# Transformer block with mLSTM, sparse attention and a 32-expert feed-forward layer

A Trainium2 kernel in Tile, and a series of changes to it. Each change is traced through the code, then its result is given.

The kernel streams weights through `wtile()` buffers in a list of `steps`; each step loads on SP, splits a weight into a rounded part and a remainder and multiplies on PE into PSUM banks, and the last step of a pass evacuates through its `after` function. Between the steps, generators such as `th_mlstm`, `th_cmp` and `th_att` advance by one `yield` at a time and fill the other engines with recurrence and attention work. `merge_pass` gates two projections by `gm` and adds them, and `wout_pass` multiplies the sum by `w_out`. The expert part walks the list `chunks`: `fetch` loads up and down weights into a ring of 14 tiles, 8, 3 and 3 in three pools, and `fetch_more` advances it by `state["done"]`. The framework derives semaphores from tile accesses, so a read waits for the earlier writes to the same tile.

## The inputs

The reference program's inputs, by name, type and shape:

~~~text
x: float32 [1, 256, 1024]
c: float32 [1, 1024]
ada_w: float32 [1, 1024, 6144]
ada_b: float32 [1, 6144]
norm1_g: float32 [1, 1024]
w_in: float32 [1, 1024, 4384]
b_in: float32 [1, 4384]
cmp_pe_k: float32 [1, 32, 64]
cmp_w1_k: float32 [1, 32, 64, 128]
cmp_w2_k: float32 [1, 128, 64]
cmp_pe_v: float32 [1, 32, 64]
cmp_w1_v: float32 [1, 32, 64, 128]
cmp_w2_v: float32 [1, 128, 64]
ml_conv_w: float32 [1, 4, 512]
ml_conv_b: float32 [1, 512]
ml_wq: float32 [1, 4, 128, 128]
ml_wk: float32 [1, 4, 128, 128]
ml_wv: float32 [1, 4, 128, 128]
ml_f_bias: float32 [1, 4]
ml_norm_g: float32 [1, 512]
proj_a: float32 [1, 512, 1024]
proj_b: float32 [1, 512, 1024]
w_out: float32 [1, 1024, 1024]
norm2_g: float32 [1, 1024]
router_w: float32 [1, 1024, 32]
router_b: float32 [1, 32]
exp_w_up: float32 [1, 32, 1024, 2048]
exp_b_up: float32 [1, 32, 2048]
exp_w_down: float32 [1, 32, 1024, 1024]
exp_b_down: float32 [1, 32, 1024]
final_g: float32 [1024]
~~~

## The kernel

This version passes the check below. Parts that the changes do not touch are left out, as marked.

~~~python
from contextlib import ExitStack
import concourse.bass as bass
import concourse.tile as tile
from concourse import mybir
from concourse._compat import with_exitstack
F32 = mybir.dt.float32
F32R = mybir.dt.float32r
I32 = mybir.dt.int32
AF = mybir.ActivationFunctionType
OP = mybir.AluOpType
AX = mybir.AxisListType
PSUM = bass.MemoryType.PSUM
D = 1024
S = 256
NE = 32
KT = 8
SLOTS = 64
BIG = 1e32
NEG = -1e30
FMIN = -3.4028234663852886e38
NA, NB, NC = 8, 3, 3
FETCH = (2, 3, 4, 5, 6, 7, 8, 9, 10, 11, 12)
PW = 5
LOOK = 1
ML_RATE = 1
ADA0 = 1
DIRECT = 0
ADA_POOL = ()
POOL_SPLIT = {0, 1, 2, *range(5, 60, 6)}
@with_exitstack
def block_kernel(ctx, tc, x, c, ada_w, ada_b, norm1_g, w_in, b_in, cmp_pe_k, cmp_w1_k, cmp_w2_k,
# ... lines 32 to 35 left out
    PE, DVE, ACT, POOL, SP = nc.tensor, nc.vector, nc.scalar, nc.gpsimd, nc.sync
    START = {e.engine for e in (ACT, DVE, SP, PE)}
    def mm(o, a, b, start, stop):
        PE.matmul(o, a, b, start=start, stop=stop, skip_group_check=True)
    def mm3(o, r, l, xh, xl, first, last):
        mm(o, r, xh, first, False)
        mm(o, l, xh, False, False)
        mm(o, r, xl, False, last)
    def bcast_row(src, n):
        return bass.AP(tensor=src.tensor, offset=src.offset, ap=[[0, 128], [1, n]])
    def f32(ap):
        return ap.bitcast(F32)
    def hi_lo(src, hi, lo):
        ACT.activation(hi, src, AF.Copy)
        DVE.tensor_tensor(lo, src, f32(hi), op=OP.subtract)
    keep = ctx.enter_context(tc.tile_pool(name="keep", bufs=1))
    dram = ctx.enter_context(tc.tile_pool(name="dram", bufs=1, space=bass.MemoryType.DRAM))
    early, wide = ExitStack(), ExitStack()
    mid = wide.enter_context(tc.tile_pool(name="mid", bufs=1))
    mixed = ExitStack()
    mid2 = mixed.enter_context(tc.tile_pool(name="mid2", bufs=1))
    mix = ExitStack()
    prol = mix.enter_context(tc.tile_pool(name="prol", bufs=1, side="right"))
    banks = early.enter_context(tc.tile_pool(name="banks", bufs=1, space=PSUM))
    def bank(tag, bufs):
        return banks.tile([128, 512], F32, name="ps" + tag, tag=tag, bufs=bufs)
    def bank_f():
        return bank("f", 2)
    def bank_a():
        return bank("a", 4)
    def bank_o():
        return bank("o", 1)
    def bank_m():
        return bank("m", 1)
    def rsqrt(ss, mul, eps, name):
        n = ss.shape[1]
        v = keep.tile([128, n], F32, name=name + "v")
        y = keep.tile([128, n], F32, name=name + "y")
        t = keep.tile([128, n], F32, name=name + "t")
# ... lines 75 to 82 left out
    xn = keep.tile([128, 2, D], F32, name="xn", tag="x8")
    raw = prol.tile([128, 4, 128], F32, name="raw", tag="vt")
# ... lines 85 to 88 left out
    jp = prol.tile([128, 256], F32, name="jp")
# ... lines 90 to 94 left out
    def rows_of(r0, n, src):
        row_loads.append((rows[r0:r0 + n, :], src))
# ... lines 97 to 109 left out
    def load_rows(n):
        for dst, src in row_loads[:n]:
            ACT.dma_start(dst, src)
        del row_loads[:n]
    ident = keep.tile([128, 128], F32, name="ident")
    DVE.tensor_scalar(ident, jp[:, :128], 0.0, None, op0=OP.is_equal)
    ones = keep.tile([128, 128], F32, name="ones")
    DVE.memset(ones, 1.0)
    def wtile():
        return mid.tile([128, 1024], F32, name="w", tag="w", bufs=PW)
    mod = mid.tile([128, 4, 2, 2], F32, name="mod")
    ab = mid.tile([128, 8], F32, name="ab")
    sc = mid.tile([128, 8], F32, name="sc")
    sg8 = mid.tile([128, 8], F32, name="sg8")
    ss1 = mid.tile([128, 2], F32, name="ss1")
    col = mid.tile([128, 192], F32, name="col")
    xps = []
    def conditioning():
        tp = bank_m()
        PE.transpose(tp[:, 0:8], c8, ident[:8, :8])
        ACT.activation(sg8, tp[:, 0:8], AF.Sigmoid)
        DVE.tensor_tensor(sc, sg8, tp[:, 0:8], op=OP.mult)
    def norm_sums():
        for h in range(2):
            sq = mid.tile([128, D], F32, name="sq", tag="gain2")
            ACT.activation(sq, xn[:, h, :], AF.Square, accum_out=ss1[:, h:h + 1])
# ... lines 136 to 147 left out
    def columns(src, r0, r1, c0):
        tp = bank_o()
        PE.transpose(tp[:, 0:r1], src[:r1], ident[:r1, :r1])
        ACT.activation(col[:, c0 + r0:c0 + r1], tp[:, r0:r1], AF.Copy)
    accs, last_w = {}, {}
    spare = mid2.tile([128, 4, 1024], F32, name="spare", tag="gm")
    def ada_quarter(b):
        acc = accs[b] = mid.tile([128, 2, 256], F32, name="aacc", tag=("gate1", "shift2")[b % 2])
        for j in range(4):
# ... lines 157 to 160 left out
            else:
                w = mid.tile([128, 1024], F32, name="wada", tag="wada", bufs=2)
# ... lines 163 to 187 left out
    def rows_T(b):
        hTs = []
        for kt in (b * 2, b * 2 + 1):
            src = xps[kt // 2][:, (kt % 2) * 256:(kt % 2) * 256 + 256]
            hT = mid.tile([128, S], F32, name="hT", tag="hT", bufs=3)
# ... lines 193 to 199 left out
    hh = keep.tile([128, KT, S], F32R, name="hh", tag="h8")
    hl = mid.tile([128, KT, S], F32R, name="hl", tag="l8")
    trix = keep.tile([128, 128], F32, name="trix")
    POOL.tensor_scalar(trix, jp[:, :128], 0.0, None, op0=OP.is_gt)
    tri = prol.tile([128, 128], F32, name="tri")
    POOL.tensor_scalar(tri, jp[:, :128], 0.0, None, op0=OP.is_ge)
    sel = prol.tile([128, 128], F32, name="sel")
    POOL.tensor_copy(sel, ident[:, 127:128].to_broadcast([128, 128]))
    cmask = prol.tile([128, 128], F32, name="cmask")
    POOL.tensor_scalar(cmask, trix, NEG, None, op0=OP.mult)
    neg0 = prol.tile([128, 128], F32, name="neg0")
    POOL.tensor_scalar(neg0, trix, -BIG, None, op0=OP.mult)
    POOL.tensor_tensor(neg0, neg0, jp[:, :128], op=OP.add)
    neg1 = prol.tile([128, 256], F32, name="neg1")
# ... lines 214 to 217 left out
    cv = prol.tile([128, 2, 15], F32, name="cv")
    POOL.iota(cv, pattern=[[-128, 2], [16, 15]], base=0, channel_multiplier=-1,
              allow_small_or_imprecise_dtypes=True)
    cm01 = prol.tile([128, 2, 15], F32, name="cm01")
    POOL.tensor_scalar(cm01, cv, -31.0, None, op0=OP.is_le)
    cneg = prol.tile([128, 2, 15], F32, name="cneg")
    POOL.tensor_scalar(cneg, cm01, -1.0, -NEG, op0=OP.add, op1=OP.mult)
    POOL.tensor_scalar(cv, cv, 15.5, None, op0=OP.add)
    cbias = prol.tile([128, 2, 8, 15], F32, name="cbias")
    for h in range(8):
        cs = prol.tile([128, 2, 15], F32, name="cs", tag="cs", bufs=2)
        POOL.tensor_scalar(cs, cv, 2.0 ** -(h + 1), None, op0=OP.mult)
        POOL.tensor_tensor(cbias[:, :, h, :], cs, cneg, op=OP.add)
    pc = prol.tile([128, 2, 4, 2, 32], F32, name="pc")
    POOL.memset(pc, 0.0)
    fold = prol.tile([128, 32], F32, name="fold")
    POOL.tensor_tensor(fold, ident[:, 0:32], ident[:, 32:64], op=OP.add)
    for g in range(2, 4):
        POOL.tensor_tensor(fold, fold, ident[:, g * 32:(g + 1) * 32], op=OP.add)
    vcb = prol.tile([128, 2, 128], F32, name="vcb")
    POOL.memset(vcb, 0.0)
    steps = []
    def load_cols(c0, n=512):
        def load(w, j):
            SP.dma_start(w.rearrange("p (a n) -> p a n", a=2),
                         w_in[0, j * 256:(j + 1) * 256, c0:c0 + n].rearrange("(a p) n -> p a n", p=128))
        return load
    def load_k(w, j):
        wv = w.rearrange("p (a n) -> p a n", a=2)
        for (d0, c0, n) in ((0, 512, 384), (384, 1024, 128)):
            SP.dma_start(wv[:, :, d0:d0 + n],
                         w_in[0, j * 256:(j + 1) * 256, c0:c0 + n].rearrange("(a p) n -> p a n", p=128))
    def split_all(w, r, l):
        ACT.activation(r, w, AF.Copy)
        (POOL if at["split"] in POOL_SPLIT else DVE).tensor_tensor(l, w, f32(r), op=OP.subtract)
    def split_q(w, r, l):
        for a in range(2):
            cs = slice(a * 512, (a + 1) * 512)
            wi = w[:, cs].rearrange("p (g c d) -> p g c d", g=2, c=4)
            ro = r[:, cs].rearrange("p (c g d) -> p g c d", g=2, c=4)
            lo = l[:, cs].rearrange("p (c g d) -> p g c d", g=2, c=4)
            ACT.activation(ro, wi, AF.Copy)
            DVE.tensor_tensor(lo, wi, f32(ro), op=OP.subtract)
    def pass_T(load, evac, split=split_all):
        ps = []
        def prod(j):
            def f(r, l):
                if j == 0:
                    ps.extend([bank_f(), bank_f()])
                for a in range(2):
                    kt = j * 2 + a
                    for i in range(4):
                        cs = slice(a * 512 + i * 128, a * 512 + (i + 1) * 128)
                        mm3(ps[i // 2][:, (i % 2) * 256:(i % 2) * 256 + 256], r[:, cs], l[:, cs],
                            hh[:, kt, :], hl[:, kt, :], kt == 0 and i % 2 == 0, kt == 7)
                    if a == 0:
                        yield
            return f
        for j in range(4):
            steps.append(dict(load=lambda w, j=j: load(w, j), split=split, prod=prod(j),
                              after=(lambda: evac([ps[i // 2][:, (i % 2) * 256:(i % 2) * 256 + 256]
                                                   for i in range(4)])) if j == 3 else None))
    xm = mid2.tile([128, 4, 3 + S], F32, name="xm", tag="xm")
    DVE.memset(xm[:, :, 0:3], 0.0)
    sgo = mid2.tile([128, 4, S], F32, name="sgo")
    qT = prol.tile([128, 4, S], F32, name="qT")
    kvT = prol.tile([128, 4, S], F32, name="kvT")
    tok = prol.tile([128, 2, 288], F32, name="tok")
    bq = mid.tile([128, 4], F32, name="bq")
    tokb = prol.tile([128, 288], F32, name="tokb", tag="hn")
# ... lines 288 to 290 left out
    fb = prol.tile([128, 4], F32, name="fb")
    POOL.dma_start(fb, bcast_row(ml_f_bias[0], 4))
    bg = prol.tile([128, 2, 24], F32, name="bg")
    def evac_x(ps):
        for i, p in enumerate(ps):
            ACT.activation(xm[:, i, 3:], p, AF.Identity, bias=col[:, R_X + i:R_X + i + 1])
    def evac_o(ps):
        for i, p in enumerate(ps):
            ACT.activation(sgo[:, i, :], p, AF.Sigmoid, bias=col[:, R_O + i:R_O + i + 1])
    def evac_q(ps):
        for i, p in enumerate(ps):
            ACT.activation(qT[:, i, :], p, AF.Identity, bias=bq[:, i:i + 1], scale=0.125)
    def evac_k(ps):
        for i, p in enumerate(ps):
            b = R_KV + (0, 1, 2, 4)[i]
            ACT.activation(kvT[:, i, :], p, AF.Identity, bias=col[:, b:b + 1])
    def evac_g(gi):
        def f(ps):
            for i, p in enumerate(ps):
                n = gi * 4 + i
                ACT.activation(gm[:, n, :], p, AF.Identity, bias=col[:, R_G + n:R_G + n + 1])
        return f
    def pass_tok():
        ps = []
        groups = ((0, 3), (3, 3), (6, 2))
        def load(w, gi):
            k0, nk = groups[gi]
            wv = w[:, 0:nk * 288].rearrange("p (k n) -> p k n", k=nk)
            for d0, c0, n in ((0, 896, 128), (128, 1152, 152), (280, 2328, 8)):
                SP.dma_start(wv[:, :, d0:d0 + n],
                             w_in[0, k0 * 128:(k0 + nk) * 128, c0:c0 + n].rearrange("(k p) n -> p k n", p=128))
        def split(nk):
            def f(w, r, l):
                split_all(w[:, 0:nk * 288], r[:, 0:nk * 288], l[:, 0:nk * 288])
            return f
        def prod(gi):
            def f(r, l):
                if gi == 0:
                    ps.extend([bank_f(), bank_f()])
                k0, nk = groups[gi]
                for k in range(nk):
                    kt = k0 + k
                    cs = slice(k * 288, (k + 1) * 288)
                    for h in range(2):
                        t = slice(h * 128, (h + 1) * 128)
                        o = ps[h][:, 0:288]
                        mm(o, hh[:, kt, t], r[:, cs], kt == 0, False)
                        mm(o, hl[:, kt, t], r[:, cs], False, False)
                        mm(o, hh[:, kt, t], l[:, cs], False, kt == 7)
                    if k == 0:
                        yield
            return f
        def evac():
            for h in range(2):
                DVE.tensor_tensor(tok[:, h, :], ps[h][:, 0:288], tokb, op=OP.add)
            ACT.activation(bg, tok[:, :, 256:280], AF.Sigmoid)
        for gi in range(3):
            steps.append(dict(load=lambda w, gi=gi: load(w, gi), split=split(groups[gi][1]), prod=prod(gi),
                              after=evac if gi == 2 else None))
    pass_T(load_cols(1304), evac_x)
    pass_tok()
# ... lines 352 to 354 left out
    for gi in range(4):
        pass_T(load_cols(2336 + gi * 512), evac_g(gi))
    n_in = len(steps)
    mh, ml, oh, ol, yh, yl, xo = {}, {}, {}, {}, {}, {}, {}
    def merge_pass(dp):
        ps = []
        def load(w, b):
            cs = slice(dp * 256, (dp + 1) * 256)
            wv = w.rearrange("p (c n) -> p c n", c=4)
            if b == 0:
                for g in range(2):
                    SP.dma_start(wv[g * 64:(g + 1) * 64],
                                 proj_a[0, g * 256:(g + 1) * 256, cs].rearrange("(c d) n -> d c n", d=64))
            else:
                SP.dma_start(wv, proj_b[0, :, cs].rearrange("(c p) n -> p c n", p=128))
        def prod(b):
            def f(r, l):
                if b == 0:
                    ps.extend([bank_f(), bank_f()])
                    gv = gm.rearrange("p (b c) t -> p b c t", b=2)[:, :, dp * 2:dp * 2 + 2, :]
                    ACT.activation(gv, gv, AF.Sigmoid)
                xh, xl = ((oh[0], ol[0]), (yh[0], yl[0]))[b]
                for d in range(2):
                    for i in range(4):
                        cs = slice(i * 256 + d * 128, i * 256 + d * 128 + 128)
                        mm3(ps[d][:, b * 256:(b + 1) * 256], r[:, cs], l[:, cs], xh[:, i, :], xl[:, i, :],
                            b == 0 and i == 0, i == 3)
                    if d == 0:
                        yield
            return f
        def evac():
            for d in range(2):
                dc = dp * 2 + d
                t = mid.tile([128, 2, S], F32, name="mt2", tag="mt2", bufs=2)
                DVE.tensor_tensor(t, ps[d].rearrange("p (b t) -> p b t", b=2), gm[:, dc:16:8, :], op=OP.mult)
                t2 = mid.tile([128, S], F32, name="mt3", tag="hT", bufs=3)
                DVE.tensor_tensor(t2, t[:, 0], t[:, 1], op=OP.add)
                hi_lo(t2, mh[0][:, dc, :], ml[0][:, dc, :])
        for b in range(2):
            steps.append(dict(load=lambda w, b=b: load(w, b), split=split_all, prod=prod(b),
                              after=evac if b == 1 else None))
    def wout_pass(n, evac):
        def load(w, b):
            SP.dma_start(w.rearrange("p (c n) -> p c n", c=4),
                         w_out[0, b * 512:(b + 1) * 512, n * 256:(n + 1) * 256].rearrange("(c p) n -> p c n", p=128))
        def prod(b):
            def f(r, l):
                if b == 0:
                    xo[n] = bank_f()
                for i in range(4):
                    kt = b * 4 + i
                    cs = slice(i * 256, (i + 1) * 256)
                    for h in range(2):
                        t = slice(h * 128, (h + 1) * 128)
                        o = xo[n][:, h * 256:(h + 1) * 256]
                        mm(o, mh[0][:, kt, t], r[:, cs], kt == 0 and h == 0, False)
                        mm(o, mh[0][:, kt, t], l[:, cs], False, False)
                        mm(o, ml[0][:, kt, t], r[:, cs], False, kt == 7)
                    if i == 1:
                        yield
            return f
        for b in range(2):
            steps.append(dict(load=lambda w, b=b: load(w, b), split=split_all, prod=prod(b),
                              after=(lambda: evac(n)) if b == 1 else None))
    at = {"load": 0, "split": 0, "prod": 0}
    wbuf, rl = {}, {}
    def s_load():
        k = at["load"]
        if k < len(steps):
            wbuf[k] = wtile()
            steps[k]["load"](wbuf[k])
            at["load"] += 1
    def s_split(to=None):
        k = at["split"]
        if k < len(steps):
            while at["load"] <= min(k + PW - 1 if to is None else to, len(steps) - 1):
                s_load()
            w = wbuf.pop(k)
            r = mid.tile([128, 1024], F32R, name="r", tag="r", bufs=LOOK + 1)
            l = mid.tile([128, 1024], F32R, name="l", tag="l", bufs=LOOK + 1)
# ... lines 435 to 437 left out
    def s_prod(between=None):
        k = at["prod"]
        g = steps[k]["prod"](*rl.pop(k))
        next(g)
        if between:
            between()
        for _ in g:
            pass
        at["prod"] += 1
        return steps[k]["after"]
    held = [0]
    def hold_a():
        held[0] += 1
        return bank_a()
    gate2 = keep.tile([128, D], F32, name="gate2")
    mods = {}
    def th_ada():
        gate1 = mid.tile([128, D], F32, name="gate1", tag="gate1")
        shift2 = mid.tile([128, D], F32, name="shift2", tag="shift2")
        gain2 = mid.tile([128, D], F32, name="gain2", tag="gain2")
# ... lines 458 to 460 left out
        def fetch(i):
            if i < len(tiles):
                q4, kt = tiles[i]
                c0 = 2048 + q4 * 1024
                bufs[i] = mid.tile([128, 1024], F32, name="wada", tag="wada", bufs=2)
                SP.dma_start(bufs[i], ada_w[0, kt * 128:(kt + 1) * 128, c0:c0 + 1024])
        fetch(0)
        fetch(1)
        for q4, dst in enumerate((gate1, shift2, gain2, gate2)):
            if q4 == 1:
                SP.dma_start(gain2, bcast_row(norm2_g[0], D))
            a = mid.tile([128, 1024], F32, name="ada4", tag="ada4", bufs=1)
# ... lines 473 to 501 left out
    wqk = prol.tile([128, 3, 4, 128], F32, name="wqk")
    def th_mlstm():
        ks = 128.0 ** -0.5
        xc = mid2.tile([128, 4, S], F32, name="xc", tag="xc")
        for h in range(4):
            cy = prol.tile([128, 2, S], F32, name="cy", tag=("nm", "PTs")[h % 2], bufs=1)
# ... lines 508 to 516 left out
        qk = keep.tile([128, 4, 2, S], F32, name="qk", tag="x8")
# ... lines 518 to 523 left out
        vt = prol.tile([128, 2, 4, 129], F32, name="vt", tag="vt")
# ... lines 525 to 531 left out
        k0 = prol.tile([128, 4, 128], F32, name="k0")
# ... lines 533 to 537 left out
        lf = prol.tile([128, 2, 4], F32, name="lf")
        lt = prol.tile([128, 2, 4], F32, name="lt")
# ... lines 540 to 551 left out
        fm = prol.tile([128, 2, 8], F32, name="fm")
        DVE.tensor_copy(fm[:, :, 0:4], fps[:, 0:8].rearrange("p (a b) -> p a b", a=2))
        av = prol.tile([128, 2, 4], F32, name="av")
        DVE.tensor_tensor(av, tok[:, :, 280:284], fm[:, :, 0:4], op=OP.subtract)
        hn = prol.tile([128, 2, 4, 128], F32, name="hn", tag="hn")
        mv = prol.tile([128, 8, 2], F32, name="mv")
        Cn = prol.tile([128, 4, 129], F32, name="Cn")
        bc = prol.tile([128, 8], F32, name="bc")
        wcol = prol.tile([128, 4], F32, name="wcol")
        for ch in range(2):
            dg = prol.tile([128, 4, 128], F32, name="dg", tag="PTs", bufs=1)
# ... lines 563 to 568 left out
            am = prol.tile([128, 4, 128], F32, name="am", tag="am", bufs=1)
            DVE.tensor_tensor(am, ap.rearrange("p (h s) -> p h s", h=4),
                              cmask[:, None, :].to_broadcast([128, 4, 128]), op=OP.add)
            M = fm[:, ch, 4:8]
# ... lines 573 to 591 left out
            PT = prol.tile([128, 4, 128], F32, name="PT", tag="PTs", bufs=1)
            ACT.activation(PT.rearrange("p h s -> p (h s)"), tpp, AF.Copy)
            yield
            nm = prol.tile([128, 4, 129], F32, name="nm", tag="nm", bufs=1)
# ... lines 596 to 601 left out
            if ch == 0:
# ... lines 603 to 613 left out
                for h2 in range(2):
# ... lines 615 to 618 left out
                    ACT.activation(Cn[:, h2 * 2:h2 * 2 + 2, :], p.rearrange("p (a b) -> p a b", a=2)[:, :, 0:129],
                                   AF.Copy)
            else:
                wi = prol.tile([128, 4], F32, name="wi")
                DVE.tensor_tensor(wi, bc[:, 0:4], M, op=OP.subtract)
                ACT.activation(wi, wi, AF.Exp)
                for h2 in range(2):
                    p = bank_m()
# ... lines 627 to 634 left out
            mt = prol.tile([128, 4], F32, name="mt", tag="mt", bufs=2)
            DVE.tensor_tensor(mt, fm[:, ch, 0:4], M, op=OP.add)
            ACT.activation(mt, mt, AF.Exp, scale=-1.0)
            dn = prol.tile([128, 4], F32, name="dn", tag="dn", bufs=2)
            DVE.tensor_scalar(dn, nm[:, :, 128], -1.0, None, op0=OP.mult)
            DVE.tensor_tensor(dn, dn, nm[:, :, 128], op=OP.max)
            yield
            DVE.tensor_tensor(dn, dn, mt, op=OP.max)
            DVE.reciprocal(dn, dn)
            DVE.tensor_tensor(hn[:, ch], nm[:, :, 0:128], dn[:, :, None].to_broadcast([128, 4, 128]), op=OP.mult)
            for h in range(4):
                st = prol.tile([128, 6], F32, name="st", tag="st", bufs=2)
# ... lines 647 to 650 left out
        yh[0] = mid2.tile([128, 4, S], F32R, name="yh", tag="xc")
        yl[0] = mid2.tile([128, 4, S], F32R, name="yl", tag="xm")
# ... lines 653 to 658 left out
        for h2 in range(2):
# ... lines 660 to 664 left out
            for j in range(2):
                h = h2 * 2 + j
                yt = mid.tile([128, S], F32, name="yt", tag="hT", bufs=3)
                DVE.scalar_tensor_tensor(yt, p[:, j * 256:(j + 1) * 256], col[:, R_NG + h:R_NG + 1 + h], sgo[:, h, :],
                                         op0=OP.mult, op1=OP.mult)
                hi_lo(yt, yh[0][:, h, :], yl[0][:, h, :])
    kc = prol.tile([128, 15], F32, name="kc")
    pcT = prol.tile([128, 2, S], F32, name="pcT")
    w2t = prol.tile([128, 2, 64], F32, name="w2t")
    def th_cmp():
        hid = []
        def load(i, j):
            w1v = (cmp_w1_k, cmp_w1_v)[i][0].rearrange("(lo lp) d e -> (lp d) lo e", lp=2)
            wt = mid2.tile([128, 8, 128], F32, name="cw1", tag=("oh", "ol")[j])
            SP.dma_start(wt, w1v[:, j * 8:(j + 1) * 8, :])
            return wt
        cw = [load(0, 0), load(0, 1)]
        yield
        for i in range(2):
            blk = prol.tile([128, 16, 32], F32, name="blk", tag="blk", bufs=1)
# ... lines 685 to 687 left out
            for g in range(2):
                for lp in range(2):
                    gs = slice(g * 64, (g + 1) * 64)
                    src = kT[gs, lp:lp + 2]
                    src = bass.AP(tensor=src.tensor, offset=src.offset, ap=[src.ap[0], [2, 16], [16, 15]])
                    pe_ = col[gs, 128 + i * 32 + lp:128 + i * 32 + lp + 1]
                    pe_ = bass.AP(tensor=pe_.tensor, offset=pe_.offset, ap=[pe_.ap[0], [2, 16], [0, 15]])
                    DVE.tensor_tensor(blkv[lp * 64:(lp + 1) * 64, :, g, :], src, pe_, op=OP.add)
# ... lines 696 to 706 left out
            part = prol.tile([128, 128], F32, name="part", tag="part", bufs=1)
            ACT.activation(part, p[:, 0:128], AF.Copy)
            yield
            mm(p[:, 128:160], part, fold, False, True)
            yield
            hx = prol.tile([128, 30], F32, name="hx", tag="hx", bufs=2)
            u = prol.tile([128, 30], F32, name="hu", tag="hu", bufs=2)
            DVE.tensor_copy(hx, p[:, 128:158])
            held[0] -= 1
            DVE.tensor_tensor(u, hx, hx, op=OP.mult)
            DVE.tensor_scalar(u, u, 0.044715, 1.0, op0=OP.mult, op1=OP.add)
            DVE.tensor_tensor(u, u, hx, op=OP.mult)
            ACT.activation(u, u, AF.Tanh, scale=0.7978845608028654)
            DVE.tensor_scalar(hx, hx, 0.5, None, op0=OP.mult)
            yield
            hd = prol.tile([128, 2, 15], F32, name=f"hd{i}")
            DVE.scalar_tensor_tensor(hd.rearrange("p g n -> p (g n)"), u, 1.0, hx, op0=OP.add, op1=OP.mult)
            hid.append(hd)
        while held[0] > 3:
            yield
# ... lines 727 to 755 left out
        s8 = prol.tile([128, 2, 8, 15], F32, name="s8")
# ... lines 757 to 762 left out
        mx = prol.tile([128, 16], F32, name="cmx")
        DVE.tensor_reduce(mx, s8v, axis=AX.X, op=OP.max)
        DVE.tensor_tensor(s8v, s8v, mx[:, :, None].to_broadcast([128, 16, 15]), op=OP.subtract)
        ACT.activation(s8v, s8v, AF.Exp)
        yield
        for h in range(2):
            DVE.tensor_tensor(s8[:, h], s8[:, h], cm01[:, h, None, :].to_broadcast([128, 8, 15]), op=OP.mult)
        DVE.tensor_reduce(mx, s8v, axis=AX.X, op=OP.add)
        DVE.tensor_scalar(mx, mx, 1e-30, None, op0=OP.max)
        DVE.reciprocal(mx, mx)
        mx2 = mx.rearrange("p (a h) -> p a h", a=2)
        DVE.tensor_tensor(mx2, mx2, bg[:, :, 0:8], op=OP.mult)
# ... lines 775 to 786 left out
        yield
        ACT.activation(pcT.rearrange("p a b -> p (a b)"), p, AF.Copy)
        held[0] -= 1
    ob = {}
    def th_att(cc, br):
        p0 = prol.tile([128, 2, 128], F32, name="p0", tag="p0", bufs=3)
        p1 = prol.tile([128, 2, 256], F32, name="p1", tag="p1", bufs=3)
# ... lines 794 to 800 left out
        for g in range(2):
            gs = slice(g * 64, (g + 1) * 64)
            mm(psg[g][:, 0:128], qT[gs, cc, 0:128], kvT[gs, 2 + br, 0:128], True, True)
            mm(psg[g][:, 128:384], qT[gs, cc, 128:256], kvT[gs, 2 + br, :], False, True)
        yield
        m4 = prol.tile([128, 2, 2], F32, name="m4", tag="m4", bufs=3)
        s4 = prol.tile([128, 2, 2], F32, name="s4", tag="s4", bufs=3)
        for g in range(2):
            for h, pp in enumerate((p0, p1)):
                DVE.tensor_tensor_reduce(out=pp[:, g], in0=psg[g][:, (0, 128)[h]:(128, 384)[h]], in1=pp[:, g],
                                         scale=1.0, scalar=FMIN, op0=OP.add, op1=OP.max,
                                         accum_out=m4[:, h, g:g + 1])
        held[0] -= 2
        DVE.tensor_scalar(m4, m4, -1.0, None, op0=OP.mult)
        yield
        for h, pp in enumerate((p0, p1)):
            for g in range(2):
                ACT.activation(pp[:, g], pp[:, g], AF.Exp, bias=m4[:, h, g:g + 1], accum_out=s4[:, h, g:g + 1])
        yield
        DVE.reciprocal(s4, s4)
        bgv = bg.rearrange("p a (b g c) -> p a b g c", b=3, g=2)[:, :, 1 + br, :, cc]
        DVE.tensor_tensor(s4, s4, bgv, op=OP.mult)
# ... lines 823 to 836 left out
        pT = prol.tile([128, 2, 384], F32, name="pT", tag="pTs", bufs=2)
# ... lines 838 to 849 left out
    def att_end(cp):
# ... lines 851 to 853 left out
        if cp == 0:
            oh[0] = mid2.tile([128, 4, S], F32R, name="oh", tag="oh")
            ol[0] = mid2.tile([128, 4, S], F32R, name="ol", tag="ol")
# ... lines 857 to 863 left out
    def run(gen):
        try:
            return next(gen)
        except StopIteration:
            return "end"
# ... lines 869 to 877 left out
    with tc.manual_schedule(engines=START):
# ... lines 879 to 882 left out
        norm_rows()
        load_rows(len(row_loads))
        for _ in ada_quarter(0):
            pass
        columns(rows, 0, R_X, 0)
        for b in range(4):
            s_load()
            q = ada_quarter(b + 1) if b < 3 else iter(range(4))
            next(q)
            ada_columns(b)
# ... lines 893 to 901 left out
            if b == 1:
                columns(rows, R_X, NR, 0)
                columns(rows2, 0, 64, 128)
                DVE.tensor_scalar(bq, col[:, R_Q:R_Q + 4], 0.125, None, op0=OP.mult)
    tc.no_sync_barrier()
    gm = mid2.tile([128, 16, S], F32, name="gm", tag="gm")
# ... lines 908 to 911 left out
    def ml_step(k):
        nonlocal ml_need, ml_done
        if ml_t is not None and not ml_done:
            if ml_need is None or (ml_need == "tok" and k > 7) or (ml_need == "sgo" and k > 19):
                ml_need = run(ml_t)
                ml_done = ml_need == "end"
    def ada_step():
        nonlocal ada, ada3
        if ada is not None:
            r = run(ada)
            ada3 = ada3 or r == "three"
            if r == "end":
                ada = None
    def between(k):
        nonlocal cm_done
        ml_step(k)
        if cm_t is not None and k > 15 and not cm_done:
            cm_done = run(cm_t) == "end"
        if k >= ADA0:
            ada_step()
    while True:
# ... lines 933 to 944 left out
        for u in list(active):
            if run(u) == "end":
                active.remove(u)
                ended += 1
                if ended % 4 == 0:
                    while not cm_done:
                        cm_done = run(cm_t) == "end"
                    att_end(ended // 4 - 1)
        if k > 15 and next_unit < 8 and rnd - last_start >= 1 and len(active) < 3:
            cc, br = units[next_unit]
            u = th_att(cc, br)
# ... lines 956 to 961 left out
        if k < n_in:
            a = s_prod(lambda: between(k))
            if a:
                pend.append(a)
        else:
            between(k)
        if k >= n_in and ml_done and cm_done and not active and next_unit == 8 and ada3 and not pend:
# ... lines 969 to 971 left out
    mw = ctx.enter_context(tc.tile_pool(name="mw", bufs=1, side="right", reuse_waits="tile"))
    late, tail = ExitStack(), ExitStack()
    NP, NW = NE // 2, NA + NB + NC
    chunks = []
    for i in range(NE):
        chunks += [("u", i, k) for k in range(8)]
        if 1 < i < NE - 2:
            pr = i // 2 - 1
            chunks += [("d", pr * 2 + j, i % 2 * 2 + k) for k in range(2) for j in range(2)]
    chunks += [("d", pr * 2 + j, k) for pr in (NP - 2, NP - 1) for k in range(4) for j in range(2)]
    pools = [mw, None, None]
    state = {"f": 0, "done": 0}
    wt = {}
    def fetch():
        i = state["f"]
        state["f"] += 1
        at_ = i % NW
        n, of = (0, NA) if at_ < NA else (1, NB) if at_ < NA + NB else (2, NC)
        w = pools[n].tile([128, 2048], F32, name="ww", tag="w", bufs=of)
        kind, e, k = chunks[i]
        if kind == "u":
            SP.dma_start(w, exp_w_up[0, e, k * 128:(k + 1) * 128, :])
        elif e < NE - 2 or k < 3:
            SP.dma_start(w.rearrange("p (c n) -> p c n", c=2),
                         exp_w_down[0, e, k * 256:(k + 1) * 256, :].rearrange("(c p) n -> p c n", p=128))
        wt[chunks[i]] = w
        if i == len(chunks) - 1:
            for f in (6, 7):
                for ee in (NE - 2, NE - 1):
                    SP.dma_start(wt["d", ee, 3][:, (f - 6) * D:(f - 5) * D], exp_w_down[0, ee, f * 128:(f + 1) * 128, :])
    mh[0] = keep.tile([128, KT, S], F32R, name="mh", tag="h8")
    ml[0] = mid.tile([128, KT, S], F32R, name="ml", tag="l8")
    xt = keep.tile([128, 2, D], F32, name="xt", tag="x8")
    rw = mid.tile([128, KT, NE], F32, name="rw")
    rb = mid.tile([128, NE], F32, name="rb")
    ss2 = mid.tile([128, 2, 4], F32, name="ss2")
    x1d = dram.tile([128, 2, D], F32, name="x1d")
    lgp = []
    gate1, shift2, gain2 = mods["gate1"], mods["shift2"], mods["gain2"]
    def evac_out(n):
        ns = slice(n * 256, (n + 1) * 256)
        u = usv["u"]
        t = mid.tile([128, 2, 256], F32, name="xt2", tag="mt2", bufs=2)
# ... lines 1015 to 1018 left out
        for h in range(2):
            sq = mid.tile([128, 256], F32, name="sq2", tag="hT", bufs=3)
# ... lines 1021 to 1024 left out
    def logits_part(n):
# ... lines 1026 to 1031 left out
        uT = mid.tile([128, 2, 2, 128], F32, name="usT", tag="wada", bufs=2)
        ACT.activation(uT.rearrange("p h k t -> p (h k t)"), p, AF.Copy)
        if n == 0:
            lgp.append(bank_m())
# ... lines 1036 to 1041 left out
    while at["prod"] < len(steps):
# ... lines 1043 to 1057 left out
        if rnd in (1, 2):
            if rnd == 1:
                sr = keep.tile([128, NE], F32, name="sr")
                lgs = bank_m()
            h4 = rnd - 1
            sT = mid.tile([128, 4, 128], F32, name="sT", tag="mt2", bufs=2)
            p = bank_a()
            for k in range(4):
                kk = h4 * 4 + k
                PE.transpose(p[:, k * 128:(k + 1) * 128], shift2[:, kk * 128:(kk + 1) * 128], ident)
            ACT.activation(sT.rearrange("p k t -> p (k t)"), p, AF.Copy)
            for k in range(4):
                mm(lgs[:, 0:32], sT[:, k, :], rw[:, h4 * 4 + k, :], rnd == 1 and k == 0, rnd == 2 and k == 3)
            if rnd == 2:
                DVE.tensor_tensor(sr, lgs[:, 0:32], rb, op=OP.add)
        if rnd == 8:
            mixed.close()
            mpool = tail.enter_context(tc.tile_pool(name="mpool", bufs=1, side="right", reuse_waits="tile"))
            pools[1] = mpool
            rt = late.enter_context(tc.tile_pool(name="rt", bufs=1, side="right", reuse_waits="tile"))
            while ada is not None:
                ada_step()
            usv["u"] = rt.tile([128, 2, D], F32, name="us")
            sh2 = rt.tile([128, D], F32, name="sh2")
            ACT.activation(sh2, shift2, AF.Copy)
        for _ in range(FETCH.count(rnd)):
            fetch()
# ... lines 1085 to 1090 left out
    sss = rt.tile([128, 2], F32, name="sss")
# ... lines 1092 to 1094 left out
    mpa = ctx.enter_context(tc.tile_pool(name="mpa", bufs=1, reuse_waits="tile"))
    pools[2] = mpa
    def fetch_more():
        while state["f"] < len(chunks) and (state["f"] < NW or state["f"] - NW < state["done"]):
            fetch()
    r2 = rsqrt(sss, 1.0 / D, 1e-5, "n2")
    lgx = keep.tile([128, 2, NE + 4], F32, name="lgx")
# ... lines 1102 to 1105 left out
    mk = keep.tile([128, 2, NE], F32, name="mk")
    wg = keep.tile([128, 2, NE], F32, name="wg")
    mkx = rt.tile([128, 2, NE + 4], F32, name="mkx")
    t8 = rt.tile([128, 2, 8], F32, name="t8")
    nm1 = keep.tile([128, 2], F32, name="nm1")
    ex = keep.tile([128, 2, 4], F32, name="ex")
    sm = keep.tile([128, 2], F32, name="smx")
# ... lines 1113 to 1120 left out
    rk = keep.tile([128, 2, NE], F32, name="rk")
    cnt = keep.tile([128, NE], F32, name="cnt")
# ... lines 1123 to 1129 left out
    h2 = keep.tile([128, 2, D], F32, name="h2", tag="h8")
    u = usv["u"]
    def h2_rows(c):
        cs = slice(c * 512, (c + 1) * 512)
        for h in range(2):
            DVE.scalar_tensor_tensor(h2[:, h, cs], u[:, h, cs], r2[:, h:h + 1], sh2[:, cs], op0=OP.mult, op1=OP.add)
# ... lines 1136 to 1138 left out
    iot = keep.tile([128, SLOTS], F32, name="iot")
    POOL.iota(iot, pattern=[[1, SLOTS]], base=0, channel_multiplier=0, allow_small_or_imprecise_dtypes=True)
    G, GW = {}, {}
    def one_hot(g):
        G[g] = mpa.tile([128, 2, 4, SLOTS], F32, name="G", tag="G", bufs=2)
        DVE.tensor_tensor(G[g], iot[:, None, None, :].to_broadcast([128, 2, 4, SLOTS]),
                          rk[:, :, g * 4:g * 4 + 4, None].to_broadcast([128, 2, 4, SLOTS]), op=OP.is_equal)
    def one_hot_w(g):
        GW[g] = mpa.tile([128, 2, 4, SLOTS], F32, name="GW", tag="GW", bufs=2)
        DVE.tensor_tensor(GW[g], G[g], wg[:, :, g * 4:g * 4 + 4, None].to_broadcast([128, 2, 4, SLOTS]), op=OP.mult)
# ... lines 1149 to 1151 left out
    psum = ctx.enter_context(tc.tile_pool(name="psum", bufs=8, space=PSUM, reuse_waits="tile"))
    def bank(tag):
        return psum.tile([128, 512], F32, name="ps" + tag, tag=tag, bufs=2)
    XG, SC, Y, UP, GT, AA, GU, DN = {}, {}, {}, {}, {}, {}, {}, {}
    now = [0]
    queue = {}
    def later(n, f):
        queue.setdefault(now[0] + n, []).append(f)
    def tick():
        now[0] += 1
        for f in queue.pop(now[0], []):
            f()
    def gather(g, q):
        if q == 0:
            XG[g] = mpa.tile([128, KT, 4, SLOTS], F32, name="xg", tag="xg", bufs=2)
# ... lines 1167 to 1177 left out
    mpb = tail.enter_context(tc.tile_pool(name="mpb", bufs=1, side="right", reuse_waits="tile"))
    brow = mpb.tile([128, 4, 128], F32, name="brow", tag="g", bufs=1)
    POOL.dma_start(brow, exp_b_up[0].rearrange("e (f n) -> (e f) n", n=128).rearrange("(a p) n -> p a n", p=128))
    bdt = mpb.tile([128, D], F32, name="bdt", tag="bd", bufs=1)
    POOL.dma_start(bdt[:NE], exp_b_down[0])
    bup = keep.tile([128, NE, 2, 8], F32, name="bup")
    wT = mpb.tile([128, 256], F32, name="wT", tag="sc", bufs=3)
    acc = keep.tile([128, 2, D], F32, name="acc", tag="x8")
    def gates():
        for h in range(2):
            ACT.activation(wg[:, h], lgx[:, h, 0:NE], AF.Exp, bias=nm1[:, h:h + 1])
            ACT.activation(ex[:, h], ex[:, h], AF.Exp, bias=nm1[:, h:h + 1], accum_out=sm[:, h:h + 1])
        DVE.reciprocal(sm, sm)
        for h in range(2):
            DVE.scalar_tensor_tensor(wg[:, h], wg[:, h], sm[:, h:h + 1], mk[:, h], op0=OP.mult, op1=OP.mult)
        one_hot_w(0)
    def bias_up():
        p = bank("ms")
        for a in range(4):
            PE.transpose(p[:, a * 128:(a + 1) * 128], brow[:, a, :], ident)
        ACT.activation(bup.rearrange("p e a f -> p (e a f)"), p, AF.Copy)
    def gates_T():
        p = bank("ms")
        for h in range(2):
            PE.transpose(p[:NE, h * 128:(h + 1) * 128], wg[:, h], ident)
        ACT.activation(wT[:NE], p[:NE, 0:256], AF.Copy)
    def bias_down(q):
        h, ns = half(q)
        p = bank("ms")
        mm(p, wT[:NE, h * 128:(h + 1) * 128], bdt[:NE, ns], True, True)
        ACT.activation(acc[:, h, ns], p, AF.Copy)
    def half(q):
        h, n = divmod(q, 2)
        return h, slice(n * 512, (n + 1) * 512)
    def scatter_of(pr):
        g, j = divmod(pr * 2, 4)
        p = bank("ms")
        for h in range(2):
            PE.transpose(p[:, h * 128:(h + 1) * 128], GW[g][:, h, j:j + 2].rearrange("p e s -> p (e s)"), ident)
        SC[pr] = mpb.tile([128, 256], F32, name="sc", tag="sc", bufs=3)
        ACT.activation(SC[pr], p[:, 0:256], AF.Copy)
    def up_chunk(e, k):
        if k == 0:
            UP[e] = [bank("up") for _ in range(2)]
        w = wt.pop(("u", e, k))
        for n in range(4):
            r = (n % 2) * 64
            mm(UP[e][n // 2][r:r + 64, :], XG[e // 4][:, k, e % 4, :], w[:, n * 512:(n + 1) * 512], k == 0, k == 7)
    def up_evac(e):
        GU[e] = mpa.tile([128, 2, 512], F32, name="gu", tag="gu", bufs=2)
        for b in range(2):
            ACT.activation(GU[e][:, b], UP[e][b], AF.Copy)
        del UP[e]
    def turn(e):
        GT[e] = [bank("gt") for _ in range(2)]
        for b in range(2):
            for j in range(4):
                PE.transpose(GT[e][b][:, j * 128:(j + 1) * 128], GU[e][:, b, j * 128:(j + 1) * 128], ident)
        del GU[e]
    def by_f(t):
        return t.rearrange("p (j r s) -> p j r s", j=4, r=2)
    def swiglu(e):
        g = mpb.tile([128, 512], F32, name="g", tag="g", bufs=1)
        s = mpb.tile([128, 512], F32, name="s", tag="s", bufs=1)
        ln = mpb.tile([128, 512], F32, name="ln", tag="ln", bufs=1)
        if e % 2 == 0:
            AA[e // 2] = mpa.tile([128, 2, 512], F32, name="a", tag="a", bufs=2)
        a = AA[e // 2][:, e % 2]
        def bias(i):
            return bup[:, e, i, :].rearrange("p (r j) -> p j r", r=2)[:, :, :, None].to_broadcast([128, 4, 2, SLOTS])
        DVE.tensor_tensor(by_f(g), by_f(GT[e][0]), bias(0), op=OP.add)
# ... lines 1249 to 1266 left out
    def down_evac(pr):
        Y[pr] = mpa.tile([128, D], F32, name="y", tag="y", bufs=2)
# ... lines 1269 to 1289 left out
    EP = {}
    ssp = keep.tile([128, 4], F32, name="ssp")
    def squares(q):
        h, ns = half(q)
        sq = mpa.tile([128, 512], F32, name="sqf", tag="gu", bufs=2)
        ACT.activation(sq, xe[h][:, ns], AF.Square, accum_out=ssp[:, q:q + 1])
        if h:
            POOL.tensor_tensor(acc[:, h, ns], xe[h][:, ns], xe["fg"][:, ns], op=OP.mult)
    def last_loads():
        x_ = mpa.tile([128, 2, D], F32, name="xe", tag="xg", bufs=2)
        xe[0], xe[1] = x_[:, 0], x_[:, 1]
        SP.dma_start(x_, x1d)
        xe["fg"] = mpa.tile([128, D], F32, name="fg")
        SP.dma_start(xe["fg"], bcast_row(final_g, D))
    def residual(q):
        h, ns = half(q)
        POOL.tensor_tensor(acc[:, h, ns], acc[:, h, ns], gate2[:, ns], op=OP.mult)
        POOL.tensor_tensor(xe[h][:, ns], xe[h][:, ns], acc[:, h, ns], op=OP.add)
    count = keep.tile([128, 1], F32, name="count")
    count_i = keep.tile([128, 1], I32, name="count_i")
# ... lines 1310 to 1380 left out
    MORE = 96
    with tc.If(most > SLOTS):
        ov = ExitStack()
        op_ = ov.enter_context(tc.tile_pool(name="ov", bufs=1, side="right"))
        rgd = dram.tile([2, 128, 2, NE], F32, name="rgd")
        cid = dram.tile([1, NE], I32, name="cid")
        cnt_i = op_.tile([128, NE], I32, name="cnt_i")
# ... lines 1388 to 1391 left out
        with tc.For_i(0, NE, 1) as e:
            ce = op_.tile([1, 1], I32, name="ce")
            SP.dma_start(ce, cid[:, bass.ds(e, 1)])
            have = nc.values_load(ce[0:1, 0:1], min_val=0, max_val=S)
            for b in range(2):
                first_rank = SLOTS + b * MORE
                with tc.If(have > first_rank):
                    rg = op_.tile([128, 2, 2], F32, name="rg")
                    for i in range(2):
                        SP.dma_start(rg[:, i, :], rgd[i, :, :, bass.ds(e, 1)].rearrange("p h o -> p (h o)"))
                    io = op_.tile([128, MORE], F32, name="io")
                    POOL.iota(io, pattern=[[1, MORE]], base=first_rank, channel_multiplier=0,
                              allow_small_or_imprecise_dtypes=True)
                    oh_ = op_.tile([128, 2, MORE], F32, name="oneh")
                    og = op_.tile([128, 2, MORE], F32, name="oneg")
# ... lines 1407 to 1409 left out
                    so = op_.tile([128, 2, 128], F32, name="so")
# ... lines 1411 to 1414 left out
                    xo_ = op_.tile([128, KT, MORE], F32, name="xov")
# ... lines 1416 to 1420 left out
                    bu = mw.tile([128, 2048], F32, name="bov", tag="w", bufs=NA)
# ... lines 1422 to 1424 left out
                    for kt in range(KT):
                        w = mw.tile([128, 2048], F32, name="wov", tag="w", bufs=NA)
# ... lines 1427 to 1430 left out
                    gu = op_.tile([128, 2048], F32, name="guov")
# ... lines 1432 to 1435 left out
                    sg = op_.tile([128, D], F32, name="sgov")
# ... lines 1437 to 1441 left out
                    aT = op_.tile([128, KT, MORE], F32, name="aov")
# ... lines 1443 to 1447 left out
                    for k in range(4):
                        w = mw.tile([128, 2048], F32, name="wov", tag="w", bufs=NA)
# ... lines 1450 to 1457 left out
                    yo = op_.tile([128, D], F32, name="yov")
# ... lines 1459 to 1470 left out
    ssf = keep.tile([128, 2], F32, name="ssf")
# ... lines 1472 to 1479 left out
_INS = ['x', 'c', 'ada_w', 'ada_b', 'norm1_g', 'w_in', 'b_in', 'cmp_pe_k', 'cmp_w1_k', 'cmp_w2_k', 'cmp_pe_v',
# ... lines 1481 to 1483 left out
def kernel(**inputs):
# ... lines 1485 to 1491 left out
    for name in _INS:
        a = _np.ascontiguousarray(inputs[name])
        arrays[f"in_{name}"] = a
        args.append(nc.dram_tensor(f"in_{name}", a.shape, _mybir.dt.from_np(a.dtype), kind="ExternalInput").ap())
    args.append(nc.dram_tensor("out_0", (1, S, D), F32, kind="ExternalOutput").ap())
# ... lines 1497 to 1501 left out
~~~

## The check

Each version is built for the chip and then run in the instruction-level simulator with its race detector on. The run must end, and the outputs must be finite and agree with the reference within bounds. A version can fail by a data race (a PSUM bank conflict among them), a semaphore race, a deadlock, NaN or inf, wrong values, a read of memory that it has not written, or a refusal by the build. The simulator fills memory that was never written with NaN and refuses most reads of bytes that still belong to an earlier tile. Tile gives a tile its slot at its first write; tiles of one tag take their slots in the order in which the code first writes them, while other ready work may be reordered; a deadlock over slots is found when the kernel is built.

## Change 1, to the kernel above

~~~diff
--- before.py
+++ after.py
@@ -308,7 +308,7 @@
         def f(ps):
             for i, p in enumerate(ps):
                 n = gi * 4 + i
-                ACT.activation(gm[:, n, :], p, AF.Identity, bias=col[:, R_G + n:R_G + n + 1])
+                ACT.activation(gm[:, n, :], p, AF.Sigmoid, bias=col[:, R_G + n:R_G + n + 1])
         return f
     def pass_tok():
         ps = []
@@ -371,8 +371,6 @@
             def f(r, l):
                 if b == 0:
                     ps.extend([bank_f(), bank_f()])
-                    gv = gm.rearrange("p (b c) t -> p b c t", b=2)[:, :, dp * 2:dp * 2 + 2, :]
-                    ACT.activation(gv, gv, AF.Sigmoid)
                 xh, xl = ((oh[0], ol[0]), (yh[0], yl[0]))[b]
                 for d in range(2):
                     for i in range(4):
~~~

The change applies `AF.Sigmoid` with the bias in `evac_g`, where `gm` is written, and drops the in-place Sigmoid over `gv` at the start of `merge_pass`. Two things are to be checked: whether every slice of `gm` that `evac` in `merge_pass` multiplies by has passed through Sigmoid exactly once, and whether the ACTIVATE in `evac_g` adds the `col` bias before it applies the function.

`pass_T` sets `after` only on the step with `j == 3`, so each of the four calls under `for gi in range(4):` evacuates once, over four slices. With `n = gi * 4 + i` the writes cover slices 0 to 15 of `gm`, each once. `evac` in `merge_pass` reads `gm[:, dc:16:8, :]`, which is slices `dc` and `dc + 8` with `dc = dp * 2 + d`. These are the slices that the deleted `gv` named for that `dp`. Each factor of the product has therefore passed through the one Sigmoid of `evac_g`, and the DVE read waits for that ACT write through the tile's dependency.

The operand `bias=col[:, R_G + n:R_G + n + 1]` is one value per partition. The ScalarE page of the Trainium skill gives an ACTIVATE as the function of scale times input plus bias, so the bias is added first. `gm` is F32: the old pair stored the biased product and then took its Sigmoid in place with no further bias. The single ACTIVATE evaluates Sigmoid at the same argument, so `evac` multiplies by the same gates.

Verdict: it passes the check.

Result: the version passed the check.

## Change 2, to the kernel above

~~~diff
--- before.py
+++ after.py
@@ -716,11 +716,10 @@
             DVE.tensor_tensor(u, hx, hx, op=OP.mult)
             DVE.tensor_scalar(u, u, 0.044715, 1.0, op0=OP.mult, op1=OP.add)
             DVE.tensor_tensor(u, u, hx, op=OP.mult)
-            ACT.activation(u, u, AF.Tanh, scale=0.7978845608028654)
-            DVE.tensor_scalar(hx, hx, 0.5, None, op0=OP.mult)
+            ACT.activation(u, u, AF.Sigmoid, scale=1.5957691216057308)
             yield
             hd = prol.tile([128, 2, 15], F32, name=f"hd{i}")
-            DVE.scalar_tensor_tensor(hd.rearrange("p g n -> p (g n)"), u, 1.0, hx, op0=OP.add, op1=OP.mult)
+            DVE.tensor_tensor(hd.rearrange("p g n -> p (g n)"), u, hx, op=OP.mult)
             hid.append(hd)
         while held[0] > 3:
             yield
~~~

The change replaces the Tanh form of the activation in `th_cmp` by a Sigmoid of `u` with twice the scale, drops the halving of `hx`, and forms `hd` as a plain product. Two things are to be checked: whether `hx` times the Sigmoid equals half of `hx` times one plus the Tanh, and whether `hx` holds the unhalved value when `hd` is formed.

Before the activation, three DVE operations leave `u` equal to `hx` times (1 + 0.044715 `hx`²). The old form was 0.5 · `hx` · (1 + tanh(s·u)) with s = 0.7978845608028654. Since tanh(z) = 2·sigmoid(2z) − 1, the factor 0.5 · (1 + tanh(s·u)) is sigmoid(2s·u), and 2s is 1.5957691216057308, the new `scale`. Sigmoid runs to 0 and 1 at the ends, as the old factor did, so large values of `u` stay finite.

`hx` is written by `DVE.tensor_copy(hx, p[:, 128:158])`. The next three DVE operations write `u` and only read `hx`, the ACTIVATE works on `u` in place, and the halving of `hx` is the line that the diff removes. Across the `yield` the tile keeps its slot: tags `hx` and `hu` have `bufs=2`, and `for i in range(2):` makes two tiles of each. The product therefore takes the unhalved `hx` and waits for the ACT write of `u`, so `hd` has the same value.

Verdict: it passes the check.

Result: the version passed the check.

## Change 3, on top of change 2

~~~diff
--- before.py
+++ after.py
@@ -704,14 +704,9 @@
                 if i == 0:
                     cw[j] = load(1, j)
                 yield
-            part = prol.tile([128, 128], F32, name="part", tag="part", bufs=1)
-            ACT.activation(part, p[:, 0:128], AF.Copy)
-            yield
-            mm(p[:, 128:160], part, fold, False, True)
-            yield
             hx = prol.tile([128, 30], F32, name="hx", tag="hx", bufs=2)
             u = prol.tile([128, 30], F32, name="hu", tag="hu", bufs=2)
-            DVE.tensor_copy(hx, p[:, 128:158])
+            DVE.tensor_copy(hx, p[:, 0:30])
             held[0] -= 1
             DVE.tensor_tensor(u, hx, hx, op=OP.mult)
             DVE.tensor_scalar(u, u, 0.044715, 1.0, op0=OP.mult, op1=OP.add)
~~~

The change removes the copy of `p` into `part` and the matmul with `fold` from `th_cmp`, and reads `hx` from `p[:, 0:30]` instead of `p[:, 128:158]`. Two things are to be checked: whether `p[:, 0:30]` holds the complete sum over all products of the block, and whether its partitions and columns are the hidden units and the `(g n)` positions that `hd` needs.

`fold` adds the four 32-column blocks of `ident`, so `fold[k, j]` is 1 where k mod 32 equals j. The removed `mm(p[:, 128:160], part, fold, False, True)` contracts over the partitions of `part`, as the TensorE page of the Trainium skill defines a matmul. Output (m, j) is thus the sum of `part[k, m]` over k = j, j + 32, j + 64 and j + 96. `part` is a copy of `p[:, 0:128]`, so each position has four partial sums there, on four partitions 32 apart. `p[:, 0:30]` holds these parts singly; the additions over the four groups are gone.

The same matmul swapped the axes: column m of `part` became partition m of the output. In `p[:, 0:128]` the partitions are group and position, and the 128 columns are hidden units. `hd` is written through `"p g n -> p (g n)"`, hidden units on partitions and 2 · 15 positions on columns. The new `hx` instead carries partial sums of hidden units 0 to 29, laid out crosswise. The activation and the product run on finite but wrong numbers, and `hd` is wrong in every later use.

Verdict: it gives wrong values.

Result: the version gave wrong values.

~~~text
output 0 (1, 256, 1024): relative error 3.955e-01 (under 2e-2 is asked for); farthest at (0, 191, 148): 3.6725988388061523 for -2.5375816822052
~~~

## Change 4, to the kernel above

This one passes the check and is taken as given; a later change starts from it.

~~~diff
--- before.py
+++ after.py
@@ -975,10 +975,10 @@
     chunks = []
     for i in range(NE):
         chunks += [("u", i, k) for k in range(8)]
-        if 1 < i < NE - 2:
+        if i > 1:
             pr = i // 2 - 1
             chunks += [("d", pr * 2 + j, i % 2 * 2 + k) for k in range(2) for j in range(2)]
-    chunks += [("d", pr * 2 + j, k) for pr in (NP - 2, NP - 1) for k in range(4) for j in range(2)]
+    chunks += [("d", NE - 2 + j, k) for k in range(4) for j in range(2)]
     pools = [mw, None, None]
     state = {"f": 0, "done": 0}
     wt = {}
@@ -991,7 +991,7 @@
         kind, e, k = chunks[i]
         if kind == "u":
             SP.dma_start(w, exp_w_up[0, e, k * 128:(k + 1) * 128, :])
-        elif e < NE - 2 or k < 3:
+        else:
             SP.dma_start(w.rearrange("p (c n) -> p c n", c=2),
                          exp_w_down[0, e, k * 256:(k + 1) * 256, :].rearrange("(c p) n -> p c n", p=128))
         wt[chunks[i]] = w
~~~

## Change 5, on top of change 2

~~~diff
--- before.py
+++ after.py
@@ -308,7 +308,7 @@
         def f(ps):
             for i, p in enumerate(ps):
                 n = gi * 4 + i
-                ACT.activation(gm[:, n, :], p, AF.Identity, bias=col[:, R_G + n:R_G + n + 1])
+                ACT.activation(gm[:, n, :], p, AF.Sigmoid, bias=col[:, R_G + n:R_G + n + 1])
         return f
     def pass_tok():
         ps = []
~~~

The change has `evac_g` write `gm` through `AF.Sigmoid` instead of `AF.Identity`, and leaves `merge_pass` as it is. Two things are to be checked: whether the `gm` that `evac` in `merge_pass` multiplies by is the Sigmoid of the biased product, and whether all writes of `evac_g` to a slice of `gm` come before the ACTIVATE on `gv` reads it.

`evac_g` writes the sixteen slices `n = gi * 4 + i` of `gm`, now as Sigmoid of product plus bias. At `b == 0`, `prod` in `merge_pass` still executes `ACT.activation(gv, gv, AF.Sigmoid)`. For one `dp`, `gv` names slices `dp * 2`, `dp * 2 + 1` and these two plus 8. `evac` of the same pass multiplies by `gm[:, dc:16:8, :]` with `dc = dp * 2 + d`, the same four slices. Every factor is a Sigmoid of a Sigmoid. The inner result lies between 0 and 1, so the outer one lies between 0.5 and 0.731: a biased product of 0 gives 0.622 where 0.5 belongs, and a closed gate gives 0.5 where 0 belongs.

The passes that fill `gm` are steps below `n_in`, and `s_prod` takes steps in rising order. Their evacuations go to `pend`, and the printed end condition of the first loop asks for `not pend`. The ACTIVATE on `gv` thus follows the writes and waits for them, so the second Sigmoid meets finished values every time. `t`, `t2`, `mh` and `ml` carry the wrong gates into `wout_pass`, finite and without any race.

Verdict: it gives wrong values.

Result: the version gave wrong values.

~~~text
output 0 (1, 256, 1024): relative error 6.179e-01 (under 2e-2 is asked for); farthest at (0, 21, 543): -1.7577524185180664 for 5.641964435577393
~~~

## Change 6, on top of change 4

~~~diff
--- before.py
+++ after.py
@@ -995,10 +995,6 @@
             SP.dma_start(w.rearrange("p (c n) -> p c n", c=2),
                          exp_w_down[0, e, k * 256:(k + 1) * 256, :].rearrange("(c p) n -> p c n", p=128))
         wt[chunks[i]] = w
-        if i == len(chunks) - 1:
-            for f in (6, 7):
-                for ee in (NE - 2, NE - 1):
-                    SP.dma_start(wt["d", ee, 3][:, (f - 6) * D:(f - 5) * D], exp_w_down[0, ee, f * 128:(f + 1) * 128, :])
     mh[0] = keep.tile([128, KT, S], F32R, name="mh", tag="h8")
     ml[0] = mid.tile([128, KT, S], F32R, name="ml", tag="l8")
     xt = keep.tile([128, 2, D], F32, name="xt", tag="x8")
~~~

The change removes the four half-tile loads that `fetch` issued into the `("d", ee, 3)` tiles of the last two experts after the final chunk. Two things are to be checked: whether the load in the `else` branch writes the whole of each of those tiles before it is read, and whether it puts the rows of `exp_w_down` in the halves where the down matmuls expect them.

The tail of `chunks` holds `("d", NE - 2 + j, k)` for `k in range(4)`, so it includes the `k` = 3 chunk of experts 30 and 31. Their kind is not `"u"`, and the `else` branch has no condition on `e` or `k`, so it runs for both. It views the `[128, 2048]` tile as `"p (c n) -> p c n"` with `c=2`, which is 2 · 1024 columns on 128 partitions: the whole tile in one DMA. That DMA is the tile's first write, as in the version it starts from, and a matmul reading the tile waits for it.

The source is rows 768 to 1023 of one expert under `"(c p) n -> p c n"`. Rows 768 to 895 land in columns 0 to 1023, and rows 896 to 1023 in columns 1024 to 2047. The removed loop put rows `f * 128` onward into `(f - 6) * D:(f - 5) * D`: for `f` = 6 rows 768 to 895 in the first 1024 columns, for `f` = 7 rows 896 to 1023 in the second. It rewrote every element with the value already there, so the down matmuls find the same halves.

Verdict: it passes the check.

Result: the version passed the check.
